# Split of the streamed weight chunks into high and low halves: when the half tiles are taken, and the order of the low-part work in the expert loop

A Trainium2 kernel in Tile, reviewed for correctness before it was run.

## The reference

~~~python
import jax, jax.numpy as jnp
from jax import lax
import numpy as np
D_MODEL = 1024
BATCH = 1
SEQ = 256
DEPTH = 2
N_EVEN = (DEPTH + 1) // 2
N_ODD = DEPTH // 2
EPS = 1e-6
CHUNK = 128
A_WIDTH = D_MODEL // 2
A_GROUPS = 4
A_HD = A_WIDTH // A_GROUPS
B_WIDTH = D_MODEL // 2
POOL_WINDOWS = (2, 4, 8, 16)
B_GROUPS = len(POOL_WINDOWS)
B_HD = B_WIDTH // B_GROUPS
E_IN = 2 * A_WIDTH + B_WIDTH
E_OUT = A_WIDTH + B_WIDTH
C_WIDTH = D_MODEL // 2
CONV_W = 3
MLA_HEADS = 4
Q_LORA = 256
KV_LORA = 256
QK_NOPE = 128
QK_ROPE = 64
QK_HD = QK_NOPE + QK_ROPE
V_HD = 128
ROPE_THETA = 10000.0
Q_BLOCK = 128
O_IN = 3 * C_WIDTH + Q_LORA + KV_LORA + QK_ROPE
O_OUT = C_WIDTH + MLA_HEADS * V_HD
D_FF = 2816
N_EXPERTS = 8
TOP_K = 2
D_FF_EXPERT = 3584
kernel_name = "hybrid_gmlp_pool_conv_mla_moe_adaln"
def rmsnorm(x, w):
    xf = x.astype(jnp.float32)
    y = xf * lax.rsqrt(jnp.mean(xf * xf, axis=-1, keepdims=True) + EPS)
    return (y * w.astype(jnp.float32)).astype(x.dtype)
def layernorm(x, w, b):
    xf = x.astype(jnp.float32)
    mu = jnp.mean(xf, axis=-1, keepdims=True)
    var = jnp.mean(jnp.square(xf - mu), axis=-1, keepdims=True)
    y = (xf - mu) * lax.rsqrt(var + EPS)
    return (y * w.astype(jnp.float32) + b.astype(jnp.float32)).astype(x.dtype)
def swiglu(h, w_gu, w_down):
    g, u = jnp.split(h @ w_gu, 2, axis=-1)
    return (jax.nn.silu(g) * u) @ w_down
def mixer_a(uv, ln_w, ln_b, w_s, b_s):
    bsz, s, _ = uv.shape
    u, v = jnp.split(jax.nn.gelu(uv), 2, axis=-1)
    v = layernorm(v, ln_w, ln_b)
    v = v.reshape(bsz, s // CHUNK, CHUNK, A_GROUPS, A_HD)
    w = w_s * jnp.tril(jnp.ones((CHUNK, CHUNK), dtype=w_s.dtype))[None]
    sv = jnp.einsum('gts,bnsgd->bntgd', w, v) + b_s.T[None, None, :, :, None]
    return u * sv.reshape(bsz, s, A_WIDTH)
def mixer_b(p, w_grp, scale):
    bsz, s, _ = p.shape
    cs = jnp.pad(jnp.cumsum(p.astype(jnp.float32), axis=1), ((0, 0), (1, 0), (0, 0)))
    t = jnp.arange(s)
    pooled = []
    for gi, win in enumerate(POOL_WINDOWS):
        csg = cs[..., gi * B_HD:(gi + 1) * B_HD]
        hi = csg[:, 1:]
        lo = jnp.pad(csg, ((0, 0), (win - 1, 0), (0, 0)))[:, :s]
        count = jnp.minimum(t + 1, win).astype(jnp.float32)[None, :, None]
        pooled.append((hi - lo) / count)
    pooled = jnp.concatenate(pooled, axis=-1).astype(p.dtype) - p
    y = jnp.einsum('bsgd,gde->bsge', pooled.reshape(bsz, s, B_GROUPS, B_HD), w_grp)
    return y.reshape(bsz, s, B_WIDTH) * scale
def mixer_c(bch, conv_w):
    s = bch.shape[1]
    bg, cg, h = jnp.split(bch, 3, axis=-1)
    z = jnp.pad(cg * h, ((0, 0), (CONV_W - 1, 0), (0, 0)))
    conv = sum(conv_w[k] * z[:, k:k + s] for k in range(CONV_W))
    return bg * conv
def rope(x, positions):
    inv_freq = ROPE_THETA ** (-jnp.arange(0, QK_ROPE, 2, dtype=jnp.float32) / QK_ROPE)
    ang = positions.astype(jnp.float32)[..., None] * inv_freq
    cos = jnp.cos(ang)[:, :, None, :].astype(x.dtype)
    sin = jnp.sin(ang)[:, :, None, :].astype(x.dtype)
    x1, x2 = jnp.split(x, 2, axis=-1)
    return jnp.concatenate([x1 * cos - x2 * sin, x2 * cos + x1 * sin], axis=-1)
def mixer_d(cq, ckv, kpe, positions, q_a_norm, w_uq, kv_norm, w_ukv, q_norm_w, k_norm_w):
    bsz, s, _ = cq.shape
    q = (rmsnorm(cq, q_a_norm) @ w_uq).reshape(bsz, s, MLA_HEADS, QK_HD)
    kv = (rmsnorm(ckv, kv_norm) @ w_ukv).reshape(bsz, s, MLA_HEADS, QK_NOPE + V_HD)
    k_nope, v = kv[..., :QK_NOPE], kv[..., QK_NOPE:]
    k_pe = jnp.broadcast_to(kpe[:, :, None, :], (bsz, s, MLA_HEADS, QK_ROPE))
    k = jnp.concatenate([k_nope, k_pe], axis=-1)
    q = rmsnorm(q, q_norm_w)
    k = rmsnorm(k, k_norm_w)
    q = jnp.concatenate([q[..., :QK_NOPE], rope(q[..., QK_NOPE:], positions)], axis=-1)
    k = jnp.concatenate([k[..., :QK_NOPE], rope(k[..., QK_NOPE:], positions)], axis=-1)
    nb = s // Q_BLOCK
    qb = q.reshape(bsz, nb, Q_BLOCK, MLA_HEADS, QK_HD).transpose(1, 0, 2, 3, 4)
    key_pos = jnp.arange(s)
    sm_scale = QK_HD ** -0.5
    def block(args):
        qi, bi = args
        sc = jnp.einsum('bqhd,bkhd->bhqk', qi, k, preferred_element_type=jnp.float32) * sm_scale
        qpos = bi * Q_BLOCK + jnp.arange(Q_BLOCK)
        sc = jnp.where(key_pos[None, :] <= qpos[:, None], sc, -1e30)
        pr = jax.nn.softmax(sc, axis=-1).astype(v.dtype)
        return jnp.einsum('bhqk,bkhd->bqhd', pr, v)
    o = lax.map(block, (qb, jnp.arange(nb)))
    return o.transpose(1, 0, 2, 3, 4).reshape(bsz, s, MLA_HEADS * V_HD)
def moe_swiglu(h, router_w, w_gu, w_down):
    logits = (h @ router_w).astype(jnp.float32)
    top_v, top_i = lax.top_k(logits, TOP_K)
    wts = jax.nn.softmax(top_v, axis=-1)
    gates = jnp.einsum('bsk,bske->bse', wts, jax.nn.one_hot(top_i, N_EXPERTS, dtype=jnp.float32)).astype(h.dtype)
    y = jnp.zeros_like(h)
    for e in range(N_EXPERTS):
        y = y + gates[..., e:e + 1] * swiglu(h, w_gu[e], w_down[e])
    return y
def setup_inputs(seed: int = 0) -> dict:
    key = jax.random.key(seed)
    keys = jax.random.split(key, 40)
    ctr = [0]
    def nrm(shape, scale):
        k = keys[ctr[0]]
        ctr[0] += 1
        return jax.random.normal(k, shape, jnp.float32) * scale
    def gain(shape):
        return 1.0 + nrm(shape, 0.1)
    D = D_MODEL
    return {
        "x": nrm((BATCH, SEQ, D), 1.0),
        "c": nrm((BATCH, D), 1.0),
        "positions": jnp.broadcast_to(jnp.arange(SEQ, dtype=jnp.int32), (BATCH, SEQ)),
        "norm_mix_w": gain((DEPTH, D)),
        "norm_ffn_w": gain((DEPTH, D)),
        "ada_w": nrm((DEPTH, D, 6 * D), D ** -0.5),
        "ada_b": nrm((DEPTH, 6 * D), 0.02),
        "e_w_in": nrm((N_EVEN, D, E_IN), D ** -0.5),
        "a_ln_w": gain((N_EVEN, A_WIDTH)),
        "a_ln_b": nrm((N_EVEN, A_WIDTH), 0.02),
        "a_w_s": nrm((N_EVEN, A_GROUPS, CHUNK, CHUNK), CHUNK ** -0.5),
        "a_b_s": gain((N_EVEN, A_GROUPS, CHUNK)),
        "b_w_grp": nrm((N_EVEN, B_GROUPS, B_HD, B_HD), B_HD ** -0.5),
        "b_scale": gain((N_EVEN, B_WIDTH)),
        "e_w_out": nrm((N_EVEN, E_OUT, D), E_OUT ** -0.5),
        "ffn_w_gu": nrm((N_EVEN, D, 2 * D_FF), D ** -0.5),
        "ffn_w_down": nrm((N_EVEN, D_FF, D), D_FF ** -0.5),
        "o_w_in": nrm((N_ODD, D, O_IN), D ** -0.5),
        "c_conv_w": nrm((N_ODD, CONV_W, C_WIDTH), CONV_W ** -0.5),
        "q_a_norm": gain((N_ODD, Q_LORA)),
        "w_uq": nrm((N_ODD, Q_LORA, MLA_HEADS * QK_HD), Q_LORA ** -0.5),
        "kv_norm": gain((N_ODD, KV_LORA)),
        "w_ukv": nrm((N_ODD, KV_LORA, MLA_HEADS * (QK_NOPE + V_HD)), KV_LORA ** -0.5),
        "q_norm_w": gain((N_ODD, QK_HD)),
        "k_norm_w": gain((N_ODD, QK_HD)),
        "o_w_out": nrm((N_ODD, O_OUT, D), O_OUT ** -0.5),
        "router_w": nrm((N_ODD, D, N_EXPERTS), D ** -0.5),
        "moe_w_gu": nrm((N_ODD, N_EXPERTS, D, 2 * D_FF_EXPERT), D ** -0.5),
        "moe_w_down": nrm((N_ODD, N_EXPERTS, D_FF_EXPERT, D), D_FF_EXPERT ** -0.5),
    }
def reference(x, c, positions, norm_mix_w, norm_ffn_w, ada_w, ada_b,
              e_w_in, a_ln_w, a_ln_b, a_w_s, a_b_s, b_w_grp, b_scale, e_w_out,
              ffn_w_gu, ffn_w_down,
              o_w_in, c_conv_w, q_a_norm, w_uq, kv_norm, w_ukv, q_norm_w, k_norm_w,
              o_w_out, router_w, moe_w_gu, moe_w_down):
    c_act = jax.nn.silu(c)
    for layer in range(DEPTH):
        mod = c_act @ ada_w[layer] + ada_b[layer]
        sh_m, sc_m, g_m, sh_f, sc_f, g_f = [m[:, None, :] for m in jnp.split(mod, 6, axis=-1)]
        h = rmsnorm(x, norm_mix_w[layer]) * (1 + sc_m) + sh_m
        if layer % 2 == 0:
            i = layer // 2
            p = h @ e_w_in[i]
            ya = mixer_a(p[..., :2 * A_WIDTH], a_ln_w[i], a_ln_b[i], a_w_s[i], a_b_s[i])
            yb = mixer_b(p[..., 2 * A_WIDTH:], b_w_grp[i], b_scale[i])
            mix = jnp.concatenate([ya, yb], axis=-1) @ e_w_out[i]
        else:
            i = layer // 2
            p = h @ o_w_in[i]
            o0 = 3 * C_WIDTH
            o1 = o0 + Q_LORA
            o2 = o1 + KV_LORA
            yc = mixer_c(p[..., :o0], c_conv_w[i])
            yd = mixer_d(p[..., o0:o1], p[..., o1:o2], p[..., o2:], positions,
                         q_a_norm[i], w_uq[i], kv_norm[i], w_ukv[i], q_norm_w[i], k_norm_w[i])
            mix = jnp.concatenate([yc, yd], axis=-1) @ o_w_out[i]
        x = x + g_m * mix
        h = rmsnorm(x, norm_ffn_w[layer]) * (1 + sc_f) + sh_f
        if layer % 2 == 0:
            ffn = swiglu(h, ffn_w_gu[layer // 2], ffn_w_down[layer // 2])
        else:
            i = layer // 2
            ffn = moe_swiglu(h, router_w[i], moe_w_gu[i], moe_w_down[i])
        x = x + g_f * ffn
    return x
_drawn_inputs = setup_inputs
def setup_inputs(seed=0):
    import zlib
    import numpy as np
    out = dict(_drawn_inputs(seed))
    spreads = {}
    factors = {'a_ln_b': 3.388, 'q_a_norm': 3.818, 'q_norm_w': 4.895, 'k_norm_w': 5.889}
    for name, (base, spread) in spreads.items():
        noise = np.random.default_rng([zlib.crc32(name.encode()), seed]).standard_normal(out[name].shape)
        drawn = base * np.exp(spread * noise) if base else spread * noise
        out[name] = __import__('jax').numpy.asarray(drawn.astype(out[name].dtype))
    for name, factor in factors.items():
        out[name] = (out[name] * factor).astype(out[name].dtype)
    return out
~~~

## The kernel before

This version deadlocked:

~~~text
DeadlockException: Deadlock detected!
Tile L_853_4679 (needed by I-4681, InstTensorTensor from kernel.py::85) is waiting for a slot of tag 'L' of pool 'hl' (bufs=5); all of that tag's slots are held by L_839_4591, L_840_4592, L_846_4615, L_847_4616, L_852_4678.
Tile H_865_4753 (needed by I-4755, InstTensorCopy from kernel.py::83) is waiting for a slot of tag 'H' of pool 'hl' (bufs=6); all of that tag's slots are held by H_837_4587, H_838_4588, H_844_4611, H_845_4612, H_850_4674, H_851_4675.
Tile raw_906_4904 (needed by I-4905, InstDMACopy from kernel.py::69) is waiting for a slot of tag 'raw' of pool 'extra' (bufs=1); all of that tag's slots are held by raw_849_4672.
Tile raw_925_5010 (needed by I-5011, InstDMACopy from kernel.py::69) is waiting for a slot of tag 'raw' of pool 'keep' (bufs=7); all of that tag's slots are held by raw_871_4778, raw_878_4802, raw_883_4824, raw_888_4846, raw_894_4871, raw_900_4882, raw_901_4888.
If the tiles on a line above must be live at the same time, raise bufs= for their tag or give some of them another tag.
  line 1530, in kernel: with tile.TileContext(nc) as tc:
~~~

Parts that the change does not touch are left out, as marked.

~~~python
from contextlib import ExitStack
import concourse.bass as bass
import concourse.tile as tile
from concourse import mybir
from concourse._compat import with_exitstack
F32 = mybir.dt.float32
F32R = mybir.dt.float32r
BF16 = mybir.dt.bfloat16
I32 = mybir.dt.int32
U32 = mybir.dt.uint32
AF = mybir.ActivationFunctionType
OP = mybir.AluOpType
AX = mybir.AxisListType
PSUM = bass.MemoryType.PSUM
D = 1024
S = 256
KD = 8
DFF = 2816
NE = 8
EFF = 3584
EPS = 1e-6
CH = 2048
RING = 5
RING2 = 7
HB, LB = 6, 5
NJ = DFF // 128
K_NM, K_NF, K_AB, K_BS, K_CV, K_QA, K_KV = 0, 16, 32, 128, 132, 144, 146
K_QW, K_KW = 148, 149
RANKS = (7, 3, 0, 4, 1, 5, 2, 6)
CAPS = (128, 64, 128, 64, 128, 64, 128, 64)
NCOLS = 150
R_LW, R_LB, R_BS, R_CNT, R_QP, R_IF = 0, 512, 1024, 1536, 2048, 2176
NROWS = 2208
@with_exitstack
def trunk_kernel(ctx, tc, x_in, c_in, pos_in, cols_in, rows_in,
# ... lines 36 to 39 left out
    per = ctx.enter_context(tc.tile_pool(name="per", bufs=1))
    ring = ctx.enter_context(tc.tile_pool(name="ring", bufs=RING))
    hl = ctx.enter_context(tc.tile_pool(name="hl", bufs=3))
    psA = ctx.enter_context(tc.tile_pool(name="psA", bufs=4, space=PSUM))
    psB = ctx.enter_context(tc.tile_pool(name="psB", bufs=2, space=PSUM))
    psT = ctx.enter_context(tc.tile_pool(name="psT", bufs=2, space=PSUM))
    dense = ctx.enter_context(ExitStack())
    wide = dense.enter_context(tc.tile_pool(name="wide", bufs=1))
    acols = dense.enter_context(tc.tile_pool(name="acols", bufs=1))
    xnp = dense.enter_context(tc.tile_pool(name="xnp", bufs=2))
    adp = dense.enter_context(tc.tile_pool(name="adp", bufs=2))
    class Phase:
        def __init__(self, name, side="left", **bufs):
            self.cm, self.bufs = tc.tile_pool(name=name, bufs=1, side=side, reuse_waits="tile"), bufs
# ... lines 54 to 58 left out
        def tile(self, shape, dt, tag=None, name=None):
            return self.p.tile(shape, dt, tag=tag or name, name=name, bufs=self.bufs.get(tag, 2 if tag else 1))
# ... lines 61 to 65 left out
    def load(src, f):
        loads[0] += 1
        t = rings[loads[0] % len(rings)].tile([128, CH], F32, tag="raw", name=nm("raw"))
        sp.dma_start(t[:, :f], src)
        return t
    def split(src, f):
        return split_raw(load(src, f), f)
    class Halves:
        def __init__(self, tag, bufs, f):
            self.f = f // 2
            self.t = [hl.tile([128, CH // 2], F32R, tag=tag, name=nm(tag), bufs=bufs) for _ in range(2)]
        def __getitem__(self, at):
            half, lo = divmod(at[1].start, self.f)
            return self.t[half][:, lo:lo + at[1].stop - at[1].start]
        def half(self, q):
            return self.t[q][:, :self.f]
        def copy(self, q, raw):
            act.copy(self.half(q), raw[:, q * self.f:(q + 1) * self.f])
        def less(self, q, raw, high, eng=vec):
            eng.tensor_tensor(self.half(q), raw[:, q * self.f:(q + 1) * self.f], high.half(q).bitcast(F32), OP.subtract)
    def high_part(raw, f):
        h = Halves("H", HB, f)
        for q in range(2):
            h.copy(q, raw)
        return h
    def low_part(raw, h):
        l = Halves("L", LB, 2 * h.f)
        for q in range(2):
            l.less(q, raw, h)
        return l
    def split_raw(raw, f):
        h = high_part(raw, f)
        return h, low_part(raw, h)
    def psa(n="pa"):
        return psA.tile([128, 512], F32, tag="A", name=nm(n))
    def psb(n="pb"):
        return psB.tile([128, 512], F32, tag="B", name=nm(n))
    def pst(n="pt"):
        return psT.tile([128, 512], F32, tag="T", name=nm(n))
    cact = wide.tile([128, D], F32, tag="w4", name="cact")
    sp.dma_start(cact[0:1, :], c_in)
    cols = wide.tile([128, NCOLS], F32, name="cols")
    sp.dma_start(cols, cols_in)
    xs = []
    for i in range(2):
        t = per.tile([128, D], F32, name=f"x{i}")
        sp.dma_start(t, x_in[i * 128:(i + 1) * 128, :])
        xs.append(t)
    ident = per.tile([128, 128], F32, name="ident")
    iota = per.tile([128, 128], F32, name="iota")
    ones = wide.tile([128, 128], F32, name="ones")
    cmask = wide.tile([128, 256], F32, name="cmask")
    qkrow = wide.tile([128, 160], F32, name="qkrow")
    pos = per.tile([128, 2], I32, name="pos")
    router = wide.tile([128, KD, NE], F32, name="router")
    upper = wide.tile([128, 128], F32, name="upper")
    invf = qkrow[:, 128:160]
    gp.iota(iota, pattern=[[1, 128]], base=0, channel_multiplier=0, allow_small_or_imprecise_dtypes=True)
    dist = wide.tile([128, 128], F32, name="dist")
# ... lines 125 to 130 left out
    nhalf = per.tile([128, 8], F32, name="nhalf")
    vec.memset(nhalf, -0.5)
    with Phase("crow") as pool:
        crow = pool.tile([1, D], F32, name="crow")
        act.activation(crow, cact[0:1, :], AF.Silu)
        gp.partition_broadcast(cact, crow)
    mods = per.tile([128, 2, 48], F32, name="mods")
    def scale_col(layer, part, wcol, q):
        a = acols.tile([128, 2], F32, tag="acol", name=nm("acol"), bufs=8)
# ... lines 140 to 144 left out
    def gate_copy(pool, rows):
        g = pool.tile([128, D], F32, tag="w4", name=nm("grow"))
        for n in range(2):
            act.copy(g[:, n * 512:(n + 1) * 512], rows[n])
        return g
    def gate_row(layer, part, n, ps):
# ... lines 151 to 154 left out
    cosn = wide.tile([128, 2, 2, 32], F32, name="cosn")
    def rotary():
        posf = sm.tile([128, 2], F32, name="posf")
        vec.tensor_copy(posf, pos)
        MAGIC = 12582912.0
        P1, P2, P3 = 6.28125, 0.0019350051879882812, 3.0199157663446332e-07
        ang = sm.tile([128, 2, 32], F32, name="ang")
        vec.tensor_tensor(ang, invf[:, None, :].to_broadcast([128, 2, 32]), posf[:, :, None].to_broadcast([128, 2, 32]), OP.mult)
        kk = sm.tile([128, 2, 32], F32, name="kk")
        rr = sm.tile([128, 2, 2, 32], F32, name="rr")
# ... lines 165 to 176 left out
    def normed():
        res = []
        for i in range(2):
            ss = sm.tile([128, 4], F32, tag="ss", name=nm("ss"))
            for n in range(2):
                sq = adp.tile([128, 512], BF16, tag="junk", name=nm("sq"))
# ... lines 183 to 185 left out
            xn = xnp.tile([128, D], F32, tag="xn", name=nm("xn"))
            vec.tensor_scalar(xn, xs[i], ss[:, 3:4], None, op0=OP.mult)
            res.append(xn)
        return res
    class HT:
        def __init__(self, pool, xn, layer, ffn, split_it=True):
            self.pool, self.xn, self.layer, self.split = pool, xn, layer, split_it
            self.sc, self.sh = (4, 3) if ffn else (1, 0)
            self.ps, self.out = {}, {}
            self.w = (K_NF if ffn else K_NM) + layer * 8
            if split_it:
                self.H = pool.tile([128, KD, S], F32R, tag="w8", name=nm("hH"))
                self.L = pool.tile([128, KD, S], F32R, tag="w8", name=nm("hL"))
            else:
                self.full = pool.tile([128, KD, S], F32, tag="w8", name=nm("hF"))
# ... lines 201 to 209 left out
        def evac(self, q, on_act=False, ac=None):
            ac = ac or scale_col(self.layer, self.sc, self.w, q)
            ps = self.ps.pop(q)
            sl = slice(q * 2, q * 2 + 2)
            dst = self.pool.tile([128, 2, S], F32, tag="w2", name=nm("hf")) if self.split else self.full[:, sl, :]
            for kk in range(2):
# ... lines 216 to 219 left out
                else:
                    vec.tensor_scalar(dst[:, kk, :], src, ac[:, kk:kk + 1], sh, op0=OP.mult, op1=OP.add)
            if self.split:
                act.copy(self.H[:, sl, :], dst)
            self.out[q] = dst
        def low(self, q, eng):
            sl = slice(q * 2, q * 2 + 2)
            eng.tensor_tensor(self.L[:, sl, :], self.out.pop(q), self.H[:, sl, :].bitcast(F32), OP.subtract)
    def mm3_b(outs, ks, xH, xL, wH, wL, first, last, by_tile=False):
        tiles = list(enumerate(outs))
        for group in ([[t] for t in tiles] if by_tile else [tiles]):
            for m, k in enumerate(ks):
                for i, os_ in group:
                    for n, o in enumerate(os_):
                        pe.matmul(o, xH(k, i), wH(k, n), start=first and m == 0, stop=False)
                    for n, o in enumerate(os_):
                        pe.matmul(o, xL(k, i), wH(k, n), start=False, stop=False)
            for m, k in enumerate(ks):
                for i, os_ in group:
                    for n, o in enumerate(os_):
                        pe.matmul(o, xH(k, i), wL(k, n), start=False, stop=last and m == len(ks) - 1)
    def toks(t):
        return lambda k, i: t[:, k, i * 128:(i + 1) * 128]
    def wcols(w, k0, kw, bounds):
        return lambda k, n: w[:, (k - k0) * kw + bounds[n][0]:(k - k0) * kw + bounds[n][1]]
    def mm3_a(o, wH, wL, hH, hL):
# ... lines 246 to 248 left out
        for k in range(KD):
            pe.matmul(o, wL(k), hH[:, k, :], start=False, stop=(k == KD - 1))
    def store_hl(dH, dL, full, eng=vec):
        act.copy(dH, full)
        eng.tensor_tensor(dL, full, dH.bitcast(F32), OP.subtract)
    class Close:
        def __init__(self, pool, outs, parts, g):
            self.pool, self.outs, self.parts, self.g = pool, outs, parts, g
            self.ss = [per.tile([128, 4], F32, tag="ss", name=nm("ss"), bufs=2) for _ in range(2)]
        def products(self, i, n, only=(0, 1)):
            for q, (ks, xH, xL, wH, wL) in enumerate(self.parts):
# ... lines 260 to 264 left out
                for m, k in enumerate(ks):
                    pe.matmul(self.outs[i][n], xH(k, i), wL(k, n), start=False,
                              stop=(q == len(self.parts) - 1 and m == len(ks) - 1))
        def add(self, i, n):
            sl = slice(n * 512, (n + 1) * 512)
            t = self.pool.tile([128, 512], F32, tag="w2", name=nm("res"))
            vec.tensor_tensor(t, self.outs[i][n], self.g[:, sl], OP.mult)
            vec.tensor_tensor(xs[i][:, sl], xs[i][:, sl], t, OP.add)
        def square(self, i, n):
            sq = adp.tile([128, 512], BF16, tag="junk", name=nm("sq"))
# ... lines 275 to 290 left out
    acolf = per.tile([128, KD], F32, name="acolf")
    aR = wide.tile([128, KD, NE], F32, name="aR")
    shR = per.tile([128, NE], F32, name="shR")
    strict = per.tile([128, 128], BF16, name="strict")
    onesb = per.tile([128, 128], BF16, name="onesb")
    def router_parts():
        vec.scalar_tensor_tensor(acolf, mods[:, 1, 32:40], 1.0, cols[:, K_NF + 8:K_NF + 16], OP.add, OP.mult)
        vec.tensor_tensor(aR, router, acolf[:, :, None].to_broadcast([128, KD, NE]), OP.mult)
        vec.tensor_tensor(strict, upper, ident, OP.subtract)
        vec.memset(onesb, 1.0)
        shr = sm.tile([128, KD, NE], F32, name="shr")
        vec.tensor_tensor(shr, router, mods[:, 1, 24:32, None].to_broadcast([128, KD, NE]), OP.mult)
        shs = sm.tile([128, NE], F32, name="shs")
        vec.tensor_reduce(shs, shr.rearrange("p k e -> p e k"), AX.X, OP.add)
        ps = pst()
        pe.matmul(ps[:, :NE], ones, shs, start=True, stop=True)
        act.copy(shR, ps[:, :NE])
    class Route:
        def __init__(self, lgp, ss):
            self.lgp, self.ss = lgp, ss
            t = lambda n, w, dt=F32: per.tile([128, 2, w], dt, name=n)
            self.stat = per.tile([128, 8, NE], F32, name="stat")
# ... lines 313 to 339 left out
        def rest(self, pool, ranks, caps):
            d, oh1, oh2 = self.d, self.oh1, self.oh2
            col = lambda n: d[:, :, n:n + 1].to_broadcast([128, 2, NE])
            vec.tensor_tensor(d[:, :, 0:1], self.m2[:, :, 0:1], self.m1[:, :, 0:1], OP.subtract)
            act.activation(d[:, :, 1:2], d[:, :, 0:1], AF.Exp)
            vec.tensor_scalar(d[:, :, 2:3], d[:, :, 1:2], 1.0, None, op0=OP.add)
# ... lines 346 to 354 left out
            stat, pl = self.stat, lambda *w: pool.tile([128, *w], F32, name=nm("pl"))
            vec.tensor_copy(stat[:, 7, :], iota[:, :NE])
            key, rank, more = pl(NE), pl(NE), pl(NE, NE)
            vec.scalar_tensor_tensor(key, self.count, 8.0, iota[:, :NE], OP.mult, OP.subtract)
            vec.memset(key[:, 0:1], -100.0)
            vec.tensor_tensor(more, key[:, None, :].to_broadcast([128, NE, NE]),
# ... lines 361 to 364 left out
            prod, placed = pool.tile([128, 8, NE, NE], F32, tag="w2", name="prod"), pl(8, NE)
# ... lines 366 to 368 left out
            index = pool.tile([128, NE], I32, name="index")
            vec.tensor_copy(index, placed[:, 7, :])
            above, most = pl(NE), pl(2)
            over = pool.tile([128, 1], I32, name="over")
            vec.tensor_tensor(above, placed[:, 6, :], caps[:, :NE], OP.subtract)
            vec.tensor_reduce(most[:, 1:2], above, AX.X, OP.max)
            vec.tensor_scalar(over, most[:, 1:2], 0.0, None, op0=OP.is_gt)
            vec.memset(most[:, 0:1], 0.0)
            return placed, index, most, over
    MAN = {mybir.EngineType.PE, mybir.EngineType.Activation, mybir.EngineType.DVE}
# ... lines 379 to 383 left out
    adas = [("ada", 0, p, q) for q in range(4) for p in (4, 3)]
    order += [(eos if c == "e" else adas).pop(0) for c in "eeaeaeaaaaaa"]
    order.insert(len(order) - 2, ("gu", 0))
    more = [("ada", l, p, q) for l, p in ((0, 5), (1, 1), (1, 0), (1, 2), (1, 4), (1, 3)) for q in range(4)]
    steps = []
    for m in range(NJ // 2):
        steps += [("gu", 2 * m), ("gu", 2 * m + 1)] + ([("dn", m - 1)] if m else [])
    steps.append(("dn", NJ // 2 - 1))
    ffn_ada = {}
    n = 0
# ... lines 394 to 433 left out
    def ada_steps(l, p, q):
        raw, _ = raw_of("ada", l, p, q)
        j = p * 8 + q * 2
        def half(a):
            junk = adp.tile([128, D], BF16, tag="junk", name=nm("junk"))
# ... lines 439 to 444 left out
    BD = [(0, 512), (512, 1024)]
    with Phase("mix0", w8=5, w4=5, w2=6) as pool:
        sm = pool
        rowp = pool.tile([1, NROWS], F32, name="rowp")
        sp.dma_start(rowp, rows_in)
        lrow = pool.tile([128, 2048], F32, tag="w8", name="lrow")
        bands = pool.tile([128, 4, 3, 128], F32, tag="w8", name="bands")
        wsT = pool.tile([128, 4, 128], F32, tag="w2", name="wsT")
        wgrp = pool.tile([128, 4, 128], F32, tag="w2", name="wgrp")
# ... lines 454 to 498 left out
        uT = pool.tile([128, 4, S], F32, tag="w4", name="uT")
# ... lines 500 to 509 left out
        for i in range(2):
            v = pool.tile([128, 512], F32, tag="v", name=nm("v"))
            act.activation(v, vp[0][i], AF.Gelu_apprx_tanh)
            vs.append(v)
        for i in range(2):
            p = pool.tile([128, 512], F32, tag="pp", name=nm("pp"))
# ... lines 516 to 518 left out
        for i in range(2):
            v = vs[i]
            st = sm.tile([128, 6], F32, tag="bn", name=nm("bn"))
            vec.bn_stats(st, v)
            mv = sm.tile([128, 2], F32, tag="mv", name=nm("mv"))
            vec.bn_aggr(mv, st)
            r = sm.tile([128, 1], F32, tag="lrs", name=nm("lrs"))
# ... lines 526 to 531 left out
        catH = pool.tile([128, KD, S], F32R, tag="w8", name="catH0")
        catL = pool.tile([128, KD, S], F32R, tag="w8", name="catL0")
        ybT = pool.tile([128, 4, S], F32, tag="w4", name="ybT")
        pooled = pool.tile([128, 4, S], F32, tag="w4", name="pooled")
# ... lines 536 to 567 left out
        yaT = pool.tile([128, 4, S], F32, tag="w4", name="yaT")
# ... lines 569 to 597 left out
        xn = [xnp.tile([128, D], F32, tag="xn", name=nm("xn")) for _ in range(2)]
# ... lines 599 to 611 left out
        H_ = [Halves("H", HB, CH)]
        L_ = [Halves("L", LB, CH)]
# ... lines 614 to 632 left out
    with Phase("ffn", w8=2, w4=3, w2=3, aH=4, aL=4, sg=3) as pool:
# ... lines 634 to 670 left out
        for s_, st_ in enumerate(steps):
# ... lines 672 to 689 left out
            if st_[0] == "gu":
                sg = sm.tile([128, S], F32, tag="sg", name=nm("sg"))
                act.activation(sg, us[0], AF.Silu)
                vec.tensor_tensor(sg, sg, us[1], OP.mult)
                aH = pool.tile([128, S], F32R, tag="aH", name=nm("aH"))
                aL = pool.tile([128, S], F32R, tag="aL", name=nm("aL"))
# ... lines 696 to 702 left out
        xn = [xnp.tile([128, D], F32, tag="xn", name=nm("xn")) for _ in range(2)]
# ... lines 704 to 709 left out
        def lat_put(c, m):
            raw, f = lat_raw[c]
            for t, at, lo, hi in cuts(c * f, (c + 1) * f):
                if len(wlat[m]) == t:
                    wlat[m].append(hl.tile([128, D], F32R, tag="HL"[m], name=nm("HL"[m]), bufs=(HB, LB)[m]))
# ... lines 715 to 742 left out
    with Phase("mix1_late", w4=3, w2=2) as late, ExitStack() as early:
        sm = pool = early.enter_context(Phase("mix1", side="right", w8=2, w4=2, w2=7, cg=1, z=1, sq=1, cv=1, cb=1))
        hH = pool.tile([128, KD, S], F32R, tag="w8", name="hH1")
        hL = pool.tile([128, KD, S], F32R, tag="w8", name="hL1")
        lat = [[psa() for _ in range(2)] for _ in range(2)]
        LW = 576
        hf = {}
        def lat_h(i, half):
# ... lines 751 to 756 left out
            hf[i, half] = full = pool.tile([128, 4, 128], F32, tag="w2", name=nm("hf"))
            for kk in range(4):
# ... lines 759 to 763 left out
                else:
                    vec.tensor_scalar(full[:, kk, :], o, a, sh, op0=OP.mult, op1=OP.add)
        def lat_split(i, half, m):
            at = slice(half * 4, half * 4 + 4), slice(i * 128, (i + 1) * 128)
            if m == 0:
# ... lines 769 to 788 left out
        kpT = pool.tile([128, 2, 2, S], F32, name="kpT")
# ... lines 790 to 814 left out
        cl = [pool.tile([128, 512], F32, tag="w2", name=nm("cl")) for _ in range(2)]
# ... lines 816 to 819 left out
        cqT = [pool.tile([128, 2, S], F32R, tag="w2", name=f"cqT{q}") for q in range(4)]
        for q in range(2):
# ... lines 822 to 826 left out
            full = pool.tile([128, 2, S], F32, tag="w2", name=nm("cf"))
# ... lines 828 to 832 left out
        catcH = late.tile([128, 4, S], F32R, tag="w4", name="catcH")
        catcL = late.tile([128, 4, S], F32R, tag="w4", name="catcL")
# ... lines 835 to 842 left out
        def conv_post(c):
            ps2 = conv.pop(c)
            for cc in range(2):
                ps = ps2[:, cc * 256:(cc + 1) * 256]
                ch, what = divmod(c * 2 + cc, 3)
                if what == 0:
                    conv["cg"] = cg = sm.tile([128, S], F32, tag="cg", name=nm("cg"))
                    act.copy(cg, ps)
                elif what == 1:
                    z = sm.tile([128, S + 2], F32, tag="z", name=nm("z"))
                    gp.memset(z[:, 0:2], 0.0)
                    vec.tensor_tensor(z[:, 2:], conv["cg"], ps, OP.mult)
                    conv["cv"] = cv = sm.tile([128, S], F32, tag="cv", name=nm("cv"))
# ... lines 856 to 859 left out
                else:
                    cv, b = conv["cv"], sm.tile([128, S], F32, tag="cb", name=nm("cb"))
# ... lines 862 to 866 left out
        kpe = pool.tile([128, 2, 64], F32, name="kpe")
        kvss = pool.tile([128, 2], F32, name="kvss")
        lss = pool.tile([128, 2, 2], F32, name="lss")
        for i in range(2):
            act.copy(kpe[:, i, :], lat[i][0][:, 256:320])
        for q in range(2):
            for i in range(2):
                sq = sm.tile([128, 256], BF16, tag="sq", name=nm("sq"))
                act.activation(sq, cl[i][:, q * 256:(q + 1) * 256], AF.Square, scale=1.0 / 16.0, accum_out=lss[:, q, i:i + 1])
        for i in range(2):
            sq = sm.tile([128, 256], BF16, tag="sq", name=nm("sq"))
            act.activation(sq[:, :64], kpe[:, i, :], AF.Square, accum_out=kvss[:, i:i + 1])
        lrs = pool.tile([128, 2, 2], F32, name="lrs")
        lmv = pool.tile([128, 2, 2], F32, name="lmv")
        vec.tensor_scalar(lmv, lss, EPS, None, op0=OP.add)
        gp.tensor_tensor(lrs, lmv, nhalf[:, 0:4].rearrange("p (q i) -> p q i", q=2), OP.pow)
        lr2 = pool.tile([128, 2, 2], F32, name="lr2")
        vec.tensor_tensor(lr2, lrs, lrs, OP.mult)
        SMS = 192.0 ** -0.5
        qn = pool.tile([128, 2, 4, 128], F32, name="qn")
        qp = pool.tile([128, 2, 4, 64], F32, name="qp")
        kp = pool.tile([128, 2, 4, 64], F32, name="kp")
        kv = pool.tile([128, 2, 4, 256], F32, name="kv")
        def squares(ss, src, w):
            for h in range(src.shape[1]):
                t = sm.tile([128, 128], BF16, tag="sqj", name=nm("sqj"))
                act.activation(t[:, :w], src[:, h, :], AF.Square, accum_out=ss[:, h:h + 1])
        def head_rstd(ss, extra, r, mul):
            a = sm.tile([128, 2, 4], F32, tag="hra", name=nm("hra"))
# ... lines 896 to 899 left out
            b = sm.tile([128, 2, 4], F32, tag="hrb", name=nm("hrb"))
            gp.tensor_tensor(b, a, nhalf.rearrange("p (i h) -> p i h", i=2), OP.pow)
            c = sm.tile([128, 2, 4], F32, tag="hrc", name=nm("hrc"))
            vec.scalar_tensor_tensor(c, b, mul, lrs[:, r, :][:, :, None].to_broadcast([128, 2, 4]), OP.mult, OP.mult)
            return b, c
        def rope(eng, dst, src, heads):
            c_ = lambda q: cosn[:, :, q, :][:, :, None, :].to_broadcast([128, 2, heads, 32])
            a, b = src[..., 0:32], src[..., 32:64]
            t1 = sm.tile([128, 2, heads, 32], F32, tag=f"rp{heads}", name=nm("rp"))
            t2 = sm.tile([128, 2, heads, 32], F32, tag=f"rq{heads}", name=nm("rq"))
            eng.tensor_tensor(t1, a, c_(0), OP.mult)
            eng.tensor_tensor(t2, b, c_(1), OP.mult)
            t3 = sm.tile([128, 2, heads, 32], F32, tag=f"rp{heads}", name=nm("rp"))
            t4 = sm.tile([128, 2, heads, 32], F32, tag=f"rq{heads}", name=nm("rq"))
# ... lines 914 to 917 left out
        kr = pool.tile([128, 2, 1, 64], F32, name="kr")
        gp.tensor_tensor(kr, kpe[:, :, None, :], qkrow[:, None, None, 64:128].to_broadcast([128, 2, 1, 64]), OP.mult)
        kr2 = pool.tile([128, 2, 1, 64], F32, name="kr2")
# ... lines 921 to 934 left out
        ssn = pool.tile([128, 2, 4], F32, name="ssn")
        ssp = pool.tile([128, 2, 4], F32, name="ssp")
# ... lines 937 to 956 left out
        ssk = pool.tile([128, 2, 4], F32, name="ssk")
# ... lines 958 to 972 left out
        wqk = pool.tile([128, 1], F32, name="wqk")
        vec.tensor_tensor(wqk, cols[:, K_QW:K_QW + 1], cols[:, K_KW:K_KW + 1], OP.mult)
        nT = []
        qpT = pool.tile([128, 2, S], F32, name="qpT")
        kn = kv[:, :, :, 0:128]
        def flip_heads(n_, p_):
            a = pool.tile([128, 4, S], F32, tag="w4", name=nm("nT"))
# ... lines 980 to 1007 left out
        catdH = xnp.tile([128, 4, S], F32R, tag="xn", name="catdH")
        catdL = xnp.tile([128, 4, S], F32R, tag="xn", name="catdL")
        units = [(h2, i) for i in (1, 0) for h2 in range(2)]
        def scores(h2, i):
# ... lines 1012 to 1020 left out
            sc = sm.tile([128, 2, S], F32, tag="w2", name=nm("sc"))
            sv = sc[:, :, :nk]
            vec.tensor_tensor(sv, p3, cmask[:, None, 256 - nk:256].to_broadcast([128, 2, nk]), OP.add)
            mx = sm.tile([128, 2], F32, tag="mx", name=nm("mx"))
            vec.tensor_reduce(mx, sv, AX.X, OP.max, negate=True)
            sums = sm.tile([128, 2], F32, tag="sums", name=nm("sums"))
# ... lines 1027 to 1029 left out
        def weights(i, sv, sums):
# ... lines 1031 to 1038 left out
            prT = sm.tile([128, 512], F32, tag="w2", name=nm("prT"))
# ... lines 1040 to 1061 left out
        conv_post(5)
        wo.append(split_of("oo", 1))
        p0 = weights(units[0][1], *s0)
        p1 = weights(units[1][1], *s1)
        outs = [[psa() for _ in range(2)] for _ in range(2)]
        mm3_b(outs, *out_part(0, wo[0]), True, False)
        values(*units[0], p0)
        values(*units[1], p1)
        wo.append(split_of("oo", 2))
        p2 = weights(units[2][1], *s2)
        p3_ = weights(units[3][1], *s3)
        router_parts()
        mm3_b(outs, *out_part(1, wo[1]), False, False)
# ... lines 1075 to 1077 left out
        sm = pool = late
        wo.append(split_of("oo", 3))
        lgp = [psb("lg"), psb("lg")]
        xT = {}
        def flip(i, n):
# ... lines 1083 to 1086 left out
            if (i, n) == (1, 0):
                t = turned.tile([128, 512], F32, tag="xT", name=nm("xT"))
            else:
                if n == 0 or i == 1:
                    xT["wide"] = wide.tile([128, D], F32, tag="w4", name=nm("xT"))
                t = xT["wide"][:, n * 512:(n + 1) * 512]
            xT[i, n] = t = t.rearrange("p (q t) -> p q t", q=4)
            act.copy(t, ps.rearrange("p (q t) -> p q t", q=4))
        def use(i, n):
            t = xT.pop((i, n))
            for q in range(4):
                k = n * 4 + q
                pe.matmul(lgp[i][:, :NE], t[:, q, :], aR[:, k, :], start=(k == 0), stop=(k == KD - 1))
        cl_ = Close(pool, outs, [out_part(c, wo[c]) for c in (2, 3)], grow)
        route = Route(lgp, cl_.ss)
        first = [load(mgu[0, 0, c].rearrange("p k n -> p (k n)"), CH) for c in range(3)]
        firstH, firstL = [[Halves(t, b, CH) for n in range(3)] for t, b in (("H", HB), ("L", LB))]
        def high(n, q):
            firstH[n].copy(q, first[n])
        def low(n, q, eng=gp):
            firstL[n].less(q, first[n], firstH[n], eng)
        keep = ctx.enter_context(Phase("keep", side="right", raw=RING2))
        rings[:] = [ring] * 2 + [keep] * RING2 + [ring] * 3
        loads[0] = -1
        turned = early.enter_context(Phase("turned", side="right", xT=1))
        xnH, xnL = (keep.tile([128, 2, D], F32R, name=f"xn{n}") for n in "HL")
        def normed_high(i, lo=0, hi=D):
            act.activation(xnH[:, i, lo:hi], xs[i][:, lo:hi], AF.Copy, scale=cl_.ss[i][:, 3:4])
        def normed_low(i, lo=0, hi=D):
            vec.scalar_tensor_tensor(xnL[:, i, lo:hi], xs[i][:, lo:hi], cl_.ss[i][:, 3:4],
                                     xnH[:, i, lo:hi].bitcast(F32), OP.mult, OP.subtract)
        hand = ctx.enter_context(ExitStack())
        hand.enter_context(tc.manual_schedule(engines=MAN | {mybir.EngineType.Pool}))
# ... lines 1120 to 1122 left out
        cl_.square(0, 0)
        high(0, 0)
        high(0, 1)
        cl_.products(1, 0)
        cl_.add(0, 1)
# ... lines 1128 to 1138 left out
        normed_low(0, 512, D)
        high(1, 0)
        flip(1, 0)
        high(1, 1)
        low(0, 1)
        use(0, 0)
# ... lines 1145 to 1154 left out
        normed_high(1, 512, D)
        high(2, 0)
        high(2, 1)
        low(2, 0)
        early.close()
    dense.close()
    extra = ctx.enter_context(Phase("extra", side="right", raw=1))
    rings.insert(2 + RING2, extra)
    stat = route.stat
    shcol = mods[:, 1, 24:32]
    with Phase("experts", w4=1, w2=2, aTL=1, hgH=1, hgL=1, hgS=1, P=1, PT=3) as pool:
        sm = pool
        iota2 = pool.tile([128, 128], F32, name="iota2")
        ranks, caps = pool.tile([128, NE], F32, name="ranks"), pool.tile([128, 2 * NE], F32, name="caps")
        for half in range(2):
            gp.iota(iota2[:, half * 64:half * 64 + 64], pattern=[[1, 64]], base=0, channel_multiplier=0,
                    allow_small_or_imprecise_dtypes=True)
        for n in range(NE):
# ... lines 1173 to 1175 left out
        class Gather:
            def __init__(self, slots, cap, step, on_act=False):
                self.slots, self.cap, self.step, self.on_act = slots, cap, step, on_act
                self.P = pool.tile([128, 2, 128], F32R, tag="P", name=nm("P"))
                self.PT = pool.tile([128, S], F32R if cap == 128 else F32, tag="PT", name=nm("PT"))
                if cap == 128:
                    self.H = pool.tile([128, KD, 128], F32R, tag="hgH", name=nm("hgH"))
                    self.L = pool.tile([128, KD, 128], F32R, tag="hgL", name=nm("hgL"))
                else:
                    self.full = pool.tile([128, KD, 64], F32, tag="hgS", name=nm("hgS"))
# ... lines 1186 to 1197 left out
            def part(self, n):
                ps, w = self.got.pop(n), self.cap
                if w == 128:
                    fl = sm.tile([128, self.step, w], F32, tag="w2", name=nm("hgf"))
                for kk in range(self.step):
                    k = n * self.step + kk
                    o = ps[:, kk * w:(kk + 1) * w]
                    to = fl[:, kk, :] if w == 128 else self.full[:, k, :]
                    if self.on_act:
                        act.activation(to, o, AF.Identity, bias=shcol[:, k:k + 1], scale=acolf[:, k:k + 1])
                    else:
                        vec.tensor_scalar(to, o, acolf[:, k:k + 1], shcol[:, k:k + 1], op0=OP.mult, op1=OP.add)
                if w == 128:
                    at = slice(n * self.step, (n + 1) * self.step)
                    store_hl(self.H[:, at, :], self.L[:, at, :], fl)
            def back(self):
                ps = pst()
                for i in range(2):
                    pe.transpose(ps[:, i * 128:(i + 1) * 128], self.P[:, i, :].bitcast(F32), ident)
                act.copy(self.PT, ps[:, :256])
            def all(self):
                self.rows(0)
# ... lines 1220 to 1232 left out
        def up(e, j, g_):
            gu = psa("g"), psa("u")
            for c in range(4):
                up_chunk(gu, c, split(expert(mgu, e, j, c), CH), g_)
            return gu
        def gated(g, u):
            sg = sm.tile([128, 512], F32, tag="w2", name=nm("msg"))
# ... lines 1240 to 1242 left out
        def flip(sg):
# ... lines 1244 to 1246 left out
            aH = pool.tile([128, 4, 128], F32R, tag="aTH", name=nm("aTH"))
            aL = pool.tile([128, 4, 128], F32R, tag="aTL", name=nm("aTL"))
            pv = ps.rearrange("p (q t) -> p q t", q=4)
            act.copy(aH, pv)
            vec.tensor_tensor(aL, pv, aH.bitcast(F32), OP.subtract)
            return aH, aL
        def down_chunk(os_, j, c, a, w):
            mm3_b([os_], (c * 2, c * 2 + 1), lambda k, i: a[0][:, k, :], lambda k, i: a[1][:, k, :],
                  wcols(w[0], c * 2, D, BD), wcols(w[1], c * 2, D, BD), j == 0 and c == 0, j == 6 and c == 1)
        def scatter_front(os_, n):
            og = sm.tile([128, 512], F32, tag="w2", name=nm("og"))
            oH = pool.tile([128, 4, 128], F32R, tag="aTH", name=nm("oH")).rearrange("p q t -> p (q t)")
            oL = pool.tile([128, 4, 128], F32R, tag="aTL", name=nm("oL")).rearrange("p q t -> p (q t)")
# ... lines 1260 to 1269 left out
        HALF = (slice(0, 64), slice(64, 128))
        def up2_chunk(gu, c, w, g_):
            for kk in range(2):
                k = c * 2 + kk
                for n in range(2):
                    for h in range(2):
                        lo = kk * D + n * 512 + h * 256
                        pe.matmul(gu[HALF[h], n * 256:(n + 1) * 256], g_.full[:, k, :], w[:, lo:lo + 256],
                                  start=(k == 0 and n == 0), stop=(k == KD - 1), skip_group_check=True)
        def gated2(g, u):
            sg = sm.tile([128, 256], F32, tag="w2", name=nm("msg"))
# ... lines 1281 to 1283 left out
        def flip2(sg):
# ... lines 1285 to 1287 left out
            a = pool.tile([128, 2, 2, 64], F32, tag="aTH", name=nm("aS"))
            act.copy(a.rearrange("p q h t -> p (q h t)"), ps[:, 0:256])
            return a
        def down2_chunk(o, j, c, a, w):
            for kk in range(2):
                for h in range(2):
                    pe.matmul(o[HALF[h]], a[:, kk, c, :], w[:, kk * D + h * 512:kk * D + (h + 1) * 512],
                              start=(j == 0 and c == 0 and kk == 0), stop=(j == 6 and c == 1 and kk == 1))
        def scatter2_front(o):
            og = sm.tile([128, 512], F32, tag="w2", name=nm("og"))
            vec.tensor_tensor(og, o, grow2, OP.mult)
            return og
        def scatter2_back(gcol, og, g_, last=False):
            for i in range(2):
                ps = [(psa if last and i else pst)() for _ in range(2)]
                for h in range(2):
                    pe.matmul(ps[h], g_.PT[HALF[h], i * 128:(i + 1) * 128], og[HALF[h]], start=True, stop=True)
# ... lines 1305 to 1313 left out
        class Work:
# ... lines 1315 to 1318 left out
            def gather(self):
                self.g = Gather(self.slots, CAPS[self.p], 2 if self.wide else 8)
                self.g.rows(0)
                self.g.rows(1)
        def chunks(kind, n):
            p = n // 7 * 2 + (kind[0] == "S")
            return [(kind, p, n % 7, c) for c in range(4 if kind[1] == "U" else 2)]
        seq = chunks("LU", 0) + chunks("LU", 1) + chunks("LD", 0) + chunks("SU", 0)
        for n in range(1, 27):
            seq += chunks("LD", n) + chunks("LU", n + 1) + chunks("SD", n - 1) + chunks("SU", n)
        seq += chunks("LD", 27) + chunks("SD", 26) + chunks("SU", 27) + chunks("SD", 27)
        parted = [ev for ev in seq if ev[0][0] == "L"]
        AHEAD = 3
        halves = [(firstH[n], firstL[n]) for n in range(AHEAD)]
        parted = parted[AHEAD:]
        work, later = {}, []
        def at(p):
            if p not in work:
                work[p] = Work(p, placed)
            return work[p]
        def weights(kind, p, j, c):
            return expert(mgu if kind[1] == "U" else mdn, at(p).e, j, c)
        def after(n, f):
            later.append([n, f])
        def tick():
            for item in list(later):
                item[0] -= 1
                if item[0] <= 0:
                    later.remove(item)
                    item[1]()
        acts, sums, outs_ = {}, {}, {}
        def run(ev):
            kind, p, j, c = ev
            w_ = at(p)
            if kind == "LU":
                if c == 0 and p not in sums:
                    sums[p] = psa("g"), psa("u")
                up_chunk(sums[p], c, halves.pop(0), w_.g)
            elif kind == "LD":
                if (j, c) == (0, 0):
                    outs_[p] = psb("o0"), psb("o1")
                down_chunk(outs_[p], j, c, acts[p], halves.pop(0))
            elif kind == "SU":
                if c == 0:
                    sums[p] = psa("gu")
                up2_chunk(sums[p], c, load(weights(*ev), CH), w_.g)
            else:
                if (j, c) == (0, 0):
                    outs_[p] = psa("o")
                down2_chunk(outs_[p], j, c, acts[p], load(weights(*ev), CH))
            if kind[1] == "U" and c == 3:
                close_up(kind, p, j)
            if kind[0] == "L" and parted:
                nxt = parted.pop(0)
                halves.append(split(weights(*nxt), CH))
            if kind[1] == "D" and c == 1 and j == 6:
                (scatter_steps if w_.wide else scatter2_steps)(w_, outs_.pop(p))
            tick()
        def close_up(kind, p, j):
            wide_ = kind[0] == "L"
            if wide_:
                sg = gated(*sums.pop(p))
            else:
                gu = sums.pop(p)
                sg = gated2(gu[:, 0:256], gu[:, 256:512])
            def turn():
                acts[p] = (flip if wide_ else flip2)(sg)
            after(3 if wide_ else 2, turn)
            if j == 6 and p + 2 < NE:
                gather_steps(p + 2)
            if (kind, p, j) == ("LU", 0, 1):
                gather_steps(1)
        def gather_steps(p):
# ... lines 1392 to 1435 left out
        cur.part(2)
        up_chunk(sums[0], 0, halves.pop(0), cur)
        low(2, 1, vec)
        cur.part(3)
        halves.append(split(weights(*parted.pop(0)), CH))
        run(seq[1])
        placed, index, most, over = route.rest(pool, ranks, caps)
        cur.back()
        grow2 = pool.tile([128, 512], F32, name="grow2")
        for h in range(2):
            act.copy(grow2[HALF[h]], grow[HALF[h], h * 512:(h + 1) * 512])
        for ev in seq[2:]:
            run(ev)
        assert not later and not halves
        hand.close()
        rings[:] = [ring]
        with tc.If(nc.values_load(over[0:1, 0:1], min_val=0, max_val=1) > 0):
            with tc.For_i(0, 2 * NE, 1):
                oh = sm.tile([128, 2 * NE], F32, tag="oh", name="oh")
                vec.tensor_scalar(oh, iota[:, :2 * NE], most[:, 0:1], None, op0=OP.is_equal)
                vec.tensor_scalar(most[:, 0:1], most[:, 0:1], 1.0, None, op0=OP.add)
                pick = sm.tile([128, 16], F32, tag="pick", name="pick")
                jk = sm.tile([128, 2 * NE], F32, tag="jk", name="jk")
# ... lines 1459 to 1464 left out
                more = sm.tile([128, 2], I32, tag="more", name="more")
                vec.tensor_tensor(more[:, 0:1], pick[:, 6:7], pick[:, 8:9], OP.is_gt)
                vec.tensor_copy(more[:, 1:2], pick[:, 7:8])
                with tc.If(nc.values_load(more[0:1, 0:1], min_val=0, max_val=1) > 0):
                    e = nc.values_load(more[0:1, 1:2], engines=[mybir.EngineType.SP], min_val=0, max_val=NE - 1)
                    pc = [pick[:, n:n + 1] for n in range(6)]
                    vec.tensor_tensor(pick[:, 0:2], pick[:, 0:2], pick[:, 8:9].to_broadcast([128, 2]), OP.subtract)
                    g_ = Gather((pc[0:2], pc[2:4]), 128, 4).all()
                    os_ = [psb("o0"), psb("o1")]
                    for j in range(7):
                        a = flip(gated(*up(e, j, g_)))
                        for c in range(2):
                            down_chunk(os_, j, c, a, split(expert(mdn, e, j, c), CH))
                    for n in range(2):
                        scatter_back(pc[4:6], g_, n, *scatter_front(os_, n))
            finish()
def kernel(**inputs):
# ... lines 1482 to 1484 left out
    I = {k: np.asarray(v) for k, v in inputs.items()}
# ... lines 1486 to 1524 left out
    for name, a in arrays.items():
        a = cc(a)
        ins[f"in_{name}"] = a
        args.append(nc.dram_tensor(f"in_{name}", a.shape, mybir.dt.from_np(a.dtype), kind="ExternalInput").ap())
    args.append(nc.dram_tensor("out_0", (S, D), F32, kind="ExternalOutput").ap())
# ... lines 1530 to 1534 left out
~~~

## The change

The expert loop keeps three weight chunks split ahead of the tensor engine, but the pool has only five low-half slots against six high-half slots. The change takes each half tile when it is about to be written. It also postpones the second low half of every chunk until the next large-expert event, after that event's matmuls have consumed an older chunk. Vector work queued behind the split should then no longer wait for a slot that only later matmuls can free.

~~~diff
--- before.py
+++ after.py
@@ -71,19 +71,22 @@
     def split(src, f):
         return split_raw(load(src, f), f)
     class Halves:
         def __init__(self, tag, bufs, f):
-            self.f = f // 2
-            self.t = [hl.tile([128, CH // 2], F32R, tag=tag, name=nm(tag), bufs=bufs) for _ in range(2)]
+            self.f, self.t, self.tag, self.bufs = f // 2, [], tag, bufs
+        def to(self, q):
+            assert q == len(self.t)
+            self.t.append(hl.tile([128, CH // 2], F32R, tag=self.tag, name=nm(self.tag), bufs=self.bufs))
+            return self.half(q)
         def __getitem__(self, at):
             half, lo = divmod(at[1].start, self.f)
             return self.t[half][:, lo:lo + at[1].stop - at[1].start]
         def half(self, q):
             return self.t[q][:, :self.f]
         def copy(self, q, raw):
-            act.copy(self.half(q), raw[:, q * self.f:(q + 1) * self.f])
+            act.copy(self.to(q), raw[:, q * self.f:(q + 1) * self.f])
         def less(self, q, raw, high, eng=vec):
-            eng.tensor_tensor(self.half(q), raw[:, q * self.f:(q + 1) * self.f], high.half(q).bitcast(F32), OP.subtract)
+            eng.tensor_tensor(self.to(q), raw[:, q * self.f:(q + 1) * self.f], high.half(q).bitcast(F32), OP.subtract)
     def high_part(raw, f):
         h = Halves("H", HB, f)
         for q in range(2):
             h.copy(q, raw)
@@ -1346,8 +1349,19 @@
                 if item[0] <= 0:
                     later.remove(item)
                     item[1]()
         acts, sums, outs_ = {}, {}, {}
+        lows = []
+        def part_next():
+            if lows:
+                l_, raw, h_ = lows.pop()
+                l_.less(1, raw, h_)
+            if parted:
+                raw = load(weights(*parted.pop(0)), CH)
+                h_, l_ = high_part(raw, CH), Halves("L", LB, CH)
+                l_.less(0, raw, h_)
+                halves.append((h_, l_))
+                lows.append((l_, raw, h_))
         def run(ev):
             kind, p, j, c = ev
             w_ = at(p)
             if kind == "LU":
@@ -1367,11 +1381,10 @@
                     outs_[p] = psa("o")
                 down2_chunk(outs_[p], j, c, acts[p], load(weights(*ev), CH))
             if kind[1] == "U" and c == 3:
                 close_up(kind, p, j)
-            if kind[0] == "L" and parted:
-                nxt = parted.pop(0)
-                halves.append(split(weights(*nxt), CH))
+            if kind[0] == "L":
+                part_next()
             if kind[1] == "D" and c == 1 and j == 6:
                 (scatter_steps if w_.wide else scatter2_steps)(w_, outs_.pop(p))
             tick()
         def close_up(kind, p, j):
@@ -1436,9 +1449,9 @@
         cur.part(2)
         up_chunk(sums[0], 0, halves.pop(0), cur)
         low(2, 1, vec)
         cur.part(3)
-        halves.append(split(weights(*parted.pop(0)), CH))
+        part_next()
         run(seq[1])
         placed, index, most, over = route.rest(pool, ranks, caps)
         cur.back()
         grow2 = pool.tile([128, 512], F32, name="grow2")
~~~

## The check

The check is the build for the chip, then a run in the instruction-level simulator with its race detector on. The run must end, and the outputs must be finite and agree with the reference within bounds. The ways it can end:

A. it passes
B. a data race: two accesses to the same memory (SBUF, PSUM or DRAM) that nothing orders, a PSUM bank conflict among them
C. a semaphore race: a wait that different increments can meet, or an increment or clear that is not ordered with a wait and can change what the wait sees
D. deadlock or hang: instructions wait on each other for ever, whether the build finds the cycle, the simulator stops, or the run times out
E. NaN or inf turns up in an output or on the way
F. wrong values: finite, but they differ from the reference by more than the check allows
G. a read of memory that was never written or still holds another tile's data, or an access out of bounds
H. the build refuses the kernel: no space, an operand or instruction that the hardware rules do not allow, or a check of the builder such as low-precision accumulation
I. the chip stops the program with an error

## The review, before the run

**Earlier stall.** The report names `L_853` waiting while five L tiles are held. `raw_849` is in `extra`, which is index 9 of the 13-entry `rings` list, so it is the tenth load, made at the second LD0 event.
- The tiles held belong to chunks 10, 11 and 12; chunk 10 is the first LD1 chunk.
- The vector engine waits for a chunk 10 slot. Behind it in vector order is the `aL` subtraction of `flip`, run by the `tick()` that ends the same event.
- LD1 needs `aL` before it can consume chunk 10, which closes the cycle.

**L slots (5), new order.** Event m consumes chunk m, then `part_next()` writes L[1] of chunk m+2, then H[0], H[1] and L[0] of chunk m+3.
- Before event 0, chunks 0 and 1 hold two each and chunk 2 holds L[0], which is 5.
- After chunk 0 is consumed, `low(2, 1, vec)` and chunk 3's L[0] bring the count back to 5.
- After chunk m, the live set is m+1 (2), m+2 (2) and m+3 (1), which is 5.

Every L write therefore waits only on matmuls earlier in program order.

**H slots (6).** Chunks m+1, m+2 and m+3 hold two each, which is 6. These too are freed only by earlier matmuls and subtractions.

**Raw slots.** `less(1, raw, h_)` now keeps raw until the next L event. At most six S loads (two SD, four SU) come between, so the last read precedes the seventh later load. The pools come round after 13 loads: `ring` 2+3, `keep` 7, `extra` 1. The next DMA into the slot is later in program order than that read. Tile orders that DMA after both scalar copies and both vector subtractions.

**Completeness of the halves.** L[1] of chunk m+3 is written at event m+1 and read at event m+3. `__getitem__` then finds two entries in `self.t`. The last load is at event N-4 and its L[1] at N-3, because `part_next` drains `lows` even when `parted` is empty. `lows` never exceeds one entry. The explicit call before `run(seq[1])` matches the old explicit split, so the pop order of `parted` and `halves` is unchanged.

**`to(q)` and its assertion.** `high_part` and `low_part` go 0 then 1. The visible `high(n, q)` calls are in order, and `low(2, 0)` precedes `low(2, 1, vec)`. The uses of `H_` and `L_` in `mix0` and some `low` calls are left out. A direct write through `half(q)`, or q=1 first, would stop the trace with a Python error.

**PSUM.** The change touches no bank. `psA` needs two for LU, one for SU and one for the SD accumulator, against 4 slots. `psB` needs two. The flags and groups are unchanged.

**Other tight tags.** `aTL=1`: the flip after LD0 writes `aL` after LD0's last matmuls in program order. `w2`, `P`, `PT` and the hidden `gather_steps` and `scatter_steps` do not depend on this change. They were never scheduled past the old stall in this version, so a second slot cycle there cannot be excluded.

**Layout, numerics and space.** Each subtraction uses the same slice, dtype and high half as before, so values are unchanged. Tags, shapes and `bufs` are unchanged, so space is too. The late `tc.If` path still uses `split`, with two L tiles per chunk and five slots.

**Races.** Tile still generates every semaphore; the change adds no manual wait or increment. The Trainium skill's VectorE page says a same-engine read after write is not safe merely because of program order. The new code adds no unmanaged dependency of that kind.

Least trust: the hidden gather and scatter steps beyond the point where the old build stopped, then the hidden `H_`/`L_` uses.

Chances: A 76%, B 2%, C 1%, D 11%, E 1%, F 4%, G 1%, H 3%, I 1%.

Forecast: A

## The result

The version gave wrong values.

~~~text
output 0 (1, 256, 1024): relative error 2.243e-02 (under 2e-2 is asked for); farthest at (0, 196, 486): 0.7532867193222046 for -0.4976392984390259
~~~

## The repair

A later version passed the same check. Against the failing version:

~~~diff
--- before.py
+++ after.py
@@ -1390,19 +1390,19 @@
         def close_up(kind, p, j):
             wide_ = kind[0] == "L"
             if wide_:
                 sg = gated(*sums.pop(p))
             else:
                 gu = sums.pop(p)
                 sg = gated2(gu[:, 0:256], gu[:, 256:512])
             def turn():
                 acts[p] = (flip if wide_ else flip2)(sg)
-            after(3 if wide_ else 2, turn)
+            after(3 if wide_ else 1 if (p, j) == (NE - 1, 6) else 2, turn)
             if j == 6 and p + 2 < NE:
                 gather_steps(p + 2)
             if (kind, p, j) == ("LU", 0, 1):
                 gather_steps(1)
         def gather_steps(p):
             w_ = at(p)
             w_.gather()
             if w_.wide:
                 for n in range(4):
~~~

## Why

**The fault.** The last activation turn comes one event too late. The lines are in the expert loop, and the reviewed diff does not touch them:

- `close_up` defers the turn: `after(3 if wide_ else 2, turn)`.
- `turn` is the only printed line that sets the operand: `acts[p] = (flip if wide_ else flip2)(sg)`.
- `run` reads `acts[p]` in `down2_chunk(outs_[p], j, c, acts[p], ...)` and calls `tick()` only as its last step.

The tick of the event that calls `close_up` already counts. A count of 2 therefore fires at the end of the next event.

**The body of the sequence.** `seq` repeats LD n, LU n+1, SD n-1, SU n. After the last SU n event, the next event is LD n+1. The turn fires at the end of its c=0 event, well before SD n. A wide turn with count 3 fires at the end of the second SD event, after LU n+1 and before LD n+1. Both counts are right there.

**The tail.** The sequence ends with `chunks("SU", 27) + chunks("SD", 27)`, with no LD or LU between them. `chunks` gives p = 27 // 7 * 2 + 1 = 7 and j = 27 % 7 = 6.

1. SU 27, c=3: `close_up` appends `[2, turn]`, and that event's tick leaves 1.
2. SD 27, c=0: `down2_chunk` reads `acts[7]`, still the tile turned after SU 26, which is j=5. Then the tick reaches 0 and the turn runs.
3. SD 27, c=1: reads the correct j=6 tile.

`down2_chunk` with c=0 takes `a[:, kk, 0, :]` for two kk. That is 256 of the 3584 hidden units of the expert in place 7. For these units the last slice's down weights are multiplied by the activations of the slice before.

The old key exists, so Python raises nothing. The tile was written and is still tracked, so no read is refused and the values are finite. `assert not later and not halves` also holds, because the turn has run by the end. Only tokens routed to one expert are disturbed, which fits an error of 2.243e-02 against a bound of 2e-2.

**What the change did.** The run reached an output, so the deadlock was gone. The printed earlier version has the same `after` line and the same tail of `seq`. It stopped at the build, so its values were never compared.

**The repair.** The diff shown is one line: `after(3 if wide_ else 1 if (p, j) == (NE - 1, 6) else 2, turn)`. For p=7, j=6 the count is 1, so the tick of SU 27, c=3 itself runs the turn, before SD 27, c=0 reads `acts[7]`. That cures the stale operand and does not loosen the check. No other line differs, so `part_next`, `to(q)` and the half tiles are not the cause.

**Not settled.** The error of the passing version is not printed, so the share of 2.243e-02 due to ordinary rounding is unknown. The routing is not shown, so it is not known which tokens met the expert in place 7. An alternative such as placing SU 27 earlier in `seq` is not run.

## On a chip

The fault would do the same harm on a chip: the emitted matmuls name the wrong, validly written activation tile, so the result is finite and wrong with no error raised. This rests on the code, where the operand is chosen while the kernel is traced; no chip run is shown.

## The review in hindsight

The slot counts led to the right view that the old deadlock was gone, and the run bears this out.

The miss is in resting on "Each subtraction uses the same slice, dtype and high half as before, so values are unchanged." That sentence holds, but unchanged values are a comfort only if the earlier version's values were right. That version had deadlocked at the build, so nothing had ever compared them.

The review did see that the code past the stall was new ground: "They were never scheduled past the old stall in this version, so a second slot cycle there cannot be excluded." It drew only the deadlock from that, put its doubt on hidden lines, and gave F 4%.

It had even traced one deferred flip, "run by the `tick()` that ends the same event", but only near the start of the sequence. The printed tail `chunks("SU", 27) + chunks("SD", 27)`, with `after(... else 2, turn)` and `tick()` at the end of `run`, shows the late turn by the same count.

## What to carry to other kernels

When the earlier version stopped at the build, its numerics are untested, so "values unchanged" does not show that they are right; read the code past the old stall as new. Where work is deferred by a count of events, find producer and consumer at the first and last events too, because the sequence there may lack the events that give the count its slack. A dictionary entry that is overwritten can hide a late update: where the old tile is still valid, nothing raises an error, and the run shows the fault in its values.
